# A change to a kernel

A Trainium2 kernel in raw Bass. Each change is traced through the code before it is run; then its result is given, and at the end why.

## The inputs

From the reference program:

~~~python
D_MODEL = 1024
BATCH = 1
SEQ = 512
DEPTH = 1
ATTN_HEADS = 8
ATTN_HEAD_DIM = 64
ATTN_V_DIM = 2 * ATTN_HEAD_DIM
ATTN_QBLOCK = 128
LAMBDA_BASE = 0.8
LAMBDA_SCALE = 0.6
LAMBDA_DECAY = 0.3
NUM_BUCKETS = 32
MAX_DISTANCE = 128
SSM_EXPAND = 2
D_INNER = SSM_EXPAND * D_MODEL
SSM_HEAD_DIM = 64
SSM_HEADS = D_INNER // SSM_HEAD_DIM
SSM_GROUPS = 8
SSM_HEADS_PER_GROUP = SSM_HEADS // SSM_GROUPS
D_STATE = 128
CONV_WIDTH = 4
SSM_CHUNK = 128
CONV_DIM = D_INNER + 2 * SSM_GROUPS * D_STATE
N_BRANCHES = 2
N_EXPERTS = 32
TOP_K = 4
D_EXPERT = D_MODEL
SWIGLU_LIMIT = 7.0
SWIGLU_ALPHA = 1.702
MOE_BLOCK = 128
RMS_EPS = 1e-6
SSM_EPS = 1e-5
Q_COLS = ATTN_HEADS * 2 * ATTN_HEAD_DIM
K_COLS = ATTN_HEADS * 2 * ATTN_HEAD_DIM
V_COLS = ATTN_HEADS * ATTN_V_DIM
Z_COLS = D_INNER
XBC_COLS = CONV_DIM
DT_COLS = SSM_HEADS
GATE_COLS = N_BRANCHES * D_MODEL
IN_COLS = Q_COLS + K_COLS + V_COLS + Z_COLS + XBC_COLS + DT_COLS + GATE_COLS
~~~

The reference program's inputs, by name, type and shape:

~~~text
x: float32 [1, 512, 1024]
g_mix: float32 [1, 1024]
w_in: float32 [1, 1024, 11296]
q_norm_g: float32 [1, 64]
k_norm_g: float32 [1, 64]
lambda_q1: float32 [1, 64]
lambda_k1: float32 [1, 64]
lambda_q2: float32 [1, 64]
lambda_k2: float32 [1, 64]
attn_sub_g: float32 [1, 128]
rel_bias: float32 [32, 8]
w_attn_o: float32 [1, 1024, 1024]
conv_w: float32 [1, 4, 4096]
conv_b: float32 [1, 4096]
dt_bias: float32 [1, 32]
a_log: float32 [1, 32]
d_skip: float32 [1, 32]
ssm_norm_g: float32 [1, 2048]
w_ssm_o: float32 [1, 2048, 1024]
w_out: float32 [1, 1024, 1024]
g_ffn: float32 [1, 1024]
w_router: float32 [1, 1024, 32]
b_router: float32 [1, 32]
w1: float32 [1, 32, 1024, 2048]
b1: float32 [1, 32, 2048]
w2: float32 [1, 32, 1024, 1024]
b2: float32 [1, 32, 1024]
~~~

## The kernel

This version passes the check below. Parts that the changes do not touch are left out, as marked.

~~~python
import math
from contextlib import ExitStack
import numpy as np
import concourse.bass as bass
from concourse import mybir
F32 = mybir.dt.float32
F32R = mybir.dt.float32r
I32 = mybir.dt.int32
U32 = mybir.dt.uint32
ALU = mybir.AluOpType
ACT = mybir.ActivationFunctionType
AX = mybir.AxisListType.X
P = 128
D = 1024
T = 512
KT = D // P
NT = T // P
HEADS = 8
# ... lines 19 to 24 left out
PIECES = 9
MRAW, MSPLIT = 3, 3
TILE_PIECES = 5
GRAW, GSPLIT = 2, 2
GSTEP = 2 * TILE_PIECES
GATES = (TILE_PIECES, TILE_PIECES + 1, 0, 1)
FIRST_PIECES = (2, 3, 4, 7, 8, 9, 10, 11)
def piece_count(i, m):
    return m + (3 if isinstance(i, int) and i == 0 and m < TILE_PIECES else 1)
def piece_ahead(i, m):
# ... lines 35 to 40 stand in the diff
E = 32
TOPK = 4
CAP, CS = 128, 64
# ... lines 44 to 48 left out
SMALL_ROWS = [(slice(32 * n, 32 * n + 32), slice(64 * (n % 2), 64 * (n % 2) + 32)) for n in range(4)]
EMPTY = 4096.0
STEP = ((1, 0), (1, 1), (1, 2), (1, 3), (2, 0), (1, 4), (1, 5), (2, 1), (1, 6), (1, 7), (2, 2), (2, 3))
FIRST2, LAST1 = STEP.index((2, 0)), STEP.index((1, 7))
# ... lines 53 to 60 left out
def added(kind, n):
    return sum(2 if k == "C" else 1 for k, _ in ADD_ORDER[:ADD_ORDER.index((kind, n)) + 1])
# ... lines 63 to 70 left out
def down_rows(k):
    o = k // 2 * 2 * P + k % 2
    return slice(o, o + 2 * P - 1, 2)
# ... lines 74 to 95 left out
class Signal:
    def __init__(self, sem, per_step=1, unit=1, base=0):
        self.sem, self.per_step, self.unit = sem, per_step, unit
        self.first = base + (1 if unit == 1 else 0)
    def at(self, step, k):
        assert k > 0 or self.first or not isinstance(step, int) or step > 0
        return step * (self.per_step * self.unit) + (k * self.unit + self.first)
# ... lines 103 to 105 left out
class Again:
    def __init__(self, sem, base):
        self.sem, self.base = sem, base
    def at(self, n):
        return self.base + n
class Chain:
    def __init__(self, sem, per_step=0):
        self.sem, self.per_step, self.base, self.n = sem, per_step, 0, 0
# ... lines 114 to 119 left out
        at = self.base + self.n
# ... lines 121 to 128 left out
        self.t, self.size, self.at = tensor, size, 0
    def reset(self, at=0):
        self.at = at
# ... lines 132 to 148 left out
def decoder_layer(nc, x, small, consts, onehot_rows, gffn, rel_bias, par, w_mix, w_dt, w_tail, w_rt, w1, w2, b12,
                  tok_ids, pads, out):
    with ExitStack() as ctx:
# ... lines 152 to 164 left out
        bank = [ctx.enter_context(nc.psum_tensor(f"bank{b}", [P, 512], F32)) for b in range(8)]
# ... lines 166 to 182 left out
        ident, tri, after, ones, block_ones = cn("ident"), cn("tri"), cn("after"), cn("ones"), cn("block")
# ... lines 184 to 253 left out
        piece_in = [sig(f"piece_in{n}", PIECES // MRAW, 16) for n in range(MRAW)]
        phi_ready, plo_ready = sig("phi_ready", PIECES), sig("plo_ready", PIECES)
# ... lines 256 to 266 left out
        m0_ready, m0_read = sig("m0_ready", 12), sig("m0_read", 12)
# ... lines 268 to 276 left out
        osq_ready, osum_ready, oroot_ready = sig("osq_ready"), sig("osum_ready"), sig("oroot_ready")
        dve_step, act_step = Chain(sem("dve_step")), Chain(sem("act_step"))
        dve_loop, act_loop = Chain(sem("dve_loop"), DVE_LINKS), Chain(sem("act_loop"), ACT_LINKS)
        graw_in = [sig(f"graw_in{n}", GSTEP // GRAW, 16) for n in range(GRAW)]
        ghi_ready, glo_ready, gpiece_used = (sig("ghi_ready", GSTEP), sig("glo_ready", GSTEP),
                                             sig("gpiece_used", GSTEP))
        mixhi_ready, mixlo_ready = sem("mixhi_ready"), sem("mixlo_ready")
        sigm_ready, attn_out_read, ssm_out_read = sig("sigm_ready", 4), sig("attn_out_read", 2), sig("ssm_out_read", 2)
        merged_ready, mhi_ready, mlo_ready = sig("merged_ready", 2), sig("mhi_ready", 2), sig("mlo_ready", 2)
        gffn_in, wrt_in, b12_in = Again(ident_in, 16), Again(wdt_in, 16), Again(small_in, 16)
        res_ready, wout_used, x1_ready = sem("res_ready"), sem("wout_used"), sem("x1_ready")
        x1T_ready, x1T_read, rstd_ready = Again(hT_banks, 2 * NT), Again(hT_read, 2 * NT), Again(rms_ready, NT)
        gw_ready, x1g_ready, h2_ready = Again(hlo_ready, NT), Again(hhi_ready, 2 * NT), Again(h_ready, NT)
        h2_out = [sem(f"h2_out{t}") for t in range(2)]
        logit_ready, mask_ready, pos_ready = sem("logit_ready"), sem("mask_ready"), sem("pos_ready")
        hot_ready, hot_used, table_ready, slots_ready = (sem("hot_ready"), sem("hot_used"), Again(dtp_ready, 1),
                                                         Again(dtp_read, 1))
        iota_ready, route_consts = Chain(sem("iota_ready")), sem("route_consts")
        total_ready, count_ready, order_ready, rank_ready, blocks_ready = (
            Again(dist_ready, 1), Again(cums_ready, 1), Again(dist_read, 1), Again(dt_ready, 1), Again(a_ready, 1))
# ... lines 297 to 301 left out
        first_in = [Again(consts_in, 64), Again(pick_in, 32), Again(dist_in, 32)]
# ... lines 303 to 315 left out
        fin_in = [Again(x_in[t], 32) for t in range(NT)]
# ... lines 317 to 320 left out
        mix_hi, mix_lo = parts("mix_hi", [P, 3 * KT, T], big_base, 8192), parts("mix_lo", [P, 3 * KT, T], keep_base, 0)
        mixT = keep[:, 0:12288].rearrange("p (a n) -> p a n", a=3 * KT)
        mergedT = keep[:, 12288:16384].rearrange("p (a n) -> p a n", a=KT)
        merged_lo = parts("merged_lo", [P, KT, T], keep_base, 12288)
        merged_hi = parts("merged_hi", [P, KT, T], big_base, 20480)
        graw = keep[:, 20480:20480 + GRAW * D].rearrange("p (s n) -> p s n", s=GRAW)
        wout_third, third_in = keep[:, 22528:22528 + D], Again(dist_out, 32)
        g_hi = [parts(f"g_hi{n}", [P, KT, P], keep_base, 16384 + 2 * D * n) for n in range(GSPLIT)]
        g_lo = [parts(f"g_lo{n}", [P, KT, P], keep_base, 16384 + 2 * D * n + D) for n in range(GSPLIT)]
        wout_spots = [(big_base, 2 * D * k) for k in range(6)] + [(keep_base, 16384), (keep_base, 16384 + 2 * D)]
        wout_hi = [parts(f"wout_hi{k}", [P, D], base, at) for k, (base, at) in enumerate(wout_spots)]
        wout_lo = [parts(f"wout_lo{k}", [P, D], base, at + D) for k, (base, at) in enumerate(wout_spots)]
# ... lines 333 to 337 left out
        x1_buf = keep[:, 0:4096].rearrange("p (a n) -> p a n", a=NT)
# ... lines 339 to 356 left out
        iota_i, mask, before, total = rt.take(NID).bitcast(I32), rt.take(NT, E), rt.take(NT, E), rt.take(E)
# ... lines 358 to 399 left out
        spare_used = [sig("spare_used0"), sig("spare_used1"),
                      Signal(z_ready.sem, base=HEADS * 4), Signal(sigz_ready.sem, base=HEADS * 4)]
        g_idx, s_idx = sb("g_idx", [CAP, 1], I32), sb("s_idx", [P, 1], I32)
        yb_idx, ys_idx = sb("yb_idx", [CAP, 1], I32), sb("ys_idx", [P, 1], I32)
        ybidx_ready, ysidx_ready = (Signal(conv_ready.sem, base=HEADS * 4),
                                      Signal(silu_ready.sem, base=HEADS * 4))
        bias_ready = sem("bias_ready")
        x_rows = x.rearrange("a s d -> (a s) d")
        with nc.Block() as block:
            def piece_of(p):
                return p if p < 3 else (p + 3 if p < 6 else p - 3)
            def steps_of_mixer(eng, body):
                with eng.Fori(0, HEADS - 1) as i:
                    body(i, True)
                body(HEADS - 1, False)
# ... lines 415 to 417 left out
            def _(sp):
                for n in range(GRAW):
                    sp.sem_inc(graw_in[n].sem, 2 * 16)
# ... lines 421 to 428 left out
                sp.dma_start(mraw[:, 0], w_mix[0, 0]).then_inc(piece_in[0].sem, 16)
                sp.dma_start(conv.rearrange("p a b -> p (a b)")[0:32, 0:HEADS], rel_bias).then_inc(dist_in, 16)
                sp.dma_start(conv[0:32, 2, 0:GL], onehot_rows).then_inc(dist_in, 16)
                sp.dma_start(dT.rearrange("p a b -> p (a b)")[:, 0:KT * SSM_H], w_dt).then_inc(wdt_in, 16)
                sp.dma_start(mraw[:, 1], w_mix[0, 1]).then_inc(piece_in[1].sem, 16)
# ... lines 434 to 440 left out
                sp.dma_start(mraw[:, 2], w_mix[0, 2]).then_inc(piece_in[2].sem, 16)
                def load(p):
                    sp.wait_ge(plo_ready.sem, plo_ready.at(0, p - MRAW + 1))
                    sp.dma_start(mraw[:, p % MRAW], w_mix[0, piece_of(p)]).then_inc(piece_in[p % MRAW].sem, 16)
                sp.wait_ge(dist_read, 1)
                sp.dma_start(dist_rows, conv[0:HEADS, 1, 0:GL]).then_inc(dist_out, 16)
# ... lines 447 to 455 left out
                with sp.Fori(0, HEADS - 1) as i:
                    for p in range(PIECES):
                        sp.wait_ge(plo_ready.sem, plo_ready.at(i + 1, p - MRAW + 1))
                        sp.dma_start(mraw[:, p % MRAW], w_mix[bass.ds(i + 1, 1), piece_of(p)].rearrange(
                            "a p n -> (a p) n")).then_inc(piece_in[p % MRAW].sem, 16)
# ... lines 461 to 464 left out
                for p, m in enumerate(GATES):
                    sp.wait_ge(plo_ready.sem, plo_ready.at(HEADS, p - MRAW + 1))
                    sp.dma_start(mraw[:, p % MRAW], w_tail[m]).then_inc(piece_in[p % MRAW].sem, 16)
                sp.dma_start(y_blocks[HEADS - 1], x_rows[0:2 * P, :]).then_inc(y_filled, 16)
                sp.wait_ge(proj_done.sem, proj_done.at(HEADS - 1, 10))
                sp.dma_start(first_raw, w_tail[2]).then_inc(graw_in[0].sem, 16)
                sp.wait_ge(ydiag_ready.sem, ydiag_ready.at(HEADS - 1, 4))
                sp.dma_start(graw[:, 1], w_tail[3]).then_inc(graw_in[1].sem, 16)
            @block.gpsimd
            def _(pool):
# ... lines 475 to 477 left out
                with pool.Fori(0, HEADS) as i:
# ... lines 479 to 490 left out
                    def make_xs(u):
                        pool.wait_ge(m0_read.sem, m0_read.at(i, u + 1))
# ... lines 493 to 509 left out
            def _(act):
# ... lines 511 to 513 left out
                act.sem_inc(ghi_ready.sem, len(GATES))
# ... lines 515 to 524 left out
                def high(t):
                    for half in range(2):
                        act.wait_ge(hT_read, 2 * t + half + 1)
                        r = (slice(None), slice(4 * half, 4 * half + 4), slice(t * P, (t + 1) * P))
                        act.activation(h_hi[r], hT[r], ACT.Copy).then_inc(hhi_ready, 1)
                def split(j, p):
                    act.wait_ge(piece_in[p % MRAW].sem, piece_in[p % MRAW].at(j, p // MRAW + 1))
                    apart(act, eps_ready)
                    if p >= 6:
                        act.wait_ge(proj_done.sem, proj_done.at(j, 0))
                        act.activation(vz_hi[:, (p - 6) * D:(p - 5) * D], mraw[:, p % MRAW], ACT.Copy).then_inc(
# ... lines 536 to 541 left out
                    act.activation(wm_hi[p % MSPLIT][:].rearrange("p a b -> p (a b)"), mraw[:, p % MRAW],
                                   ACT.Copy).then_inc(phi_ready.sem, 1)
# ... lines 544 to 590 left out
                def body(i, more):
# ... lines 592 to 595 left out
                    def squares(n):
# ... lines 597 to 599 left out
                        ch.link(act.activation(qk[:, n], proj_b[n][:], ACT.Copy))
# ... lines 601 to 605 left out
                    def take_vz(t):
# ... lines 607 to 612 left out
                        ch.link(act.activation(vz[:, t], proj_b[t % 2][:, 0:VZ], ACT.Copy))
# ... lines 614 to 617 left out
                    def take_xb(u):
                        act.wait_ge(m0_ready.sem, m0_ready.at(i, u + 1))
                        act.wait_ge(xs_ready.sem, xs_ready.at(i, 0))
                        act.activation(xb[:, u], m0_b[:, 0:3 * P], ACT.Copy).then_inc(m0_read.sem, 1)
# ... lines 622 to 633 left out
                    def take_diff(u, k):
# ... lines 635 to 637 left out
                        act.activation(dT[:, 0:u + 1, u * P:(u + 1) * P], src, ACT.Copy).then_inc(m0_read.sem, 1)
                    def norm_y(u, k):
                        act.wait_ge(y_ready.sem, y_ready.at(i, u + 1))
                        act.wait_ge(m0_ready.sem, m0_ready.at(i, k))
                        ch.link(act.activation(yn[:], ybuf, ACT.Square, accum_out=st[:, 16:17]))
# ... lines 643 to 648 stand in the diff
                        for j in range(2):
                            dst = ssmT[:, bass.ds(i * 2 + j, 1), u * P:(u + 1) * P].rearrange("p a b -> p (a b)")
                            ins = act.activation(dst, m0_b[:, j * P:(j + 1) * P], ACT.Copy,
                                                 scale=par_sb[:, bass.ds(i * NPAR + (20 + j), 1)])
                        ins.then_inc(m0_read.sem, 1)
# ... lines 654 to 699 left out
                    else:
                        act.wait_ge(graw_in[0].sem, graw_in[0].at(0, landed_raw(0, 2)))
# ... lines 702 to 707 stand in the diff
                    if more:
                        tap(i + 1, 2)
                    act.wait_ge(m1_ready.sem, m1_ready.at(i, 8))
# ... lines 711 to 716 stand in the diff
                    take_y(3, 12)
                    if more:
# ... lines 719 to 721 left out
            def _(dve):
                prime(dve, plo_ready, glo_ready, mlo_ready, conv_ready, z_ready, qk_ready, m1_read, logits_ready, max_ready, diff_ready, cbm_ready,
                      mix_ready, y_read, y_ready, attn_out_read, ssm_out_read, merged_ready, xl_ready,
                      al_ready, u_ready, act_ready, us_ready, acts_ready)
                dve.sem_inc(glo_ready.sem, len(GATES))
# ... lines 727 to 743 left out
                def low(t):
                    r = (slice(None), slice(None), slice(t * P, (t + 1) * P))
                    dve.wait_ge(hhi_ready, 2 * (t + 1))
                    dve.tensor_tensor(h_lo[r], hT[r], h_hi[r].bitcast(F32), ALU.subtract).then_inc(hlo_ready, 1)
                def split(j, p):
                    dve.wait_ge(phi_ready.sem, phi_ready.at(j, p + 1))
                    if p >= 6:
                        c = slice((p - 6) * D, (p - 5) * D)
# ... lines 752 to 754 left out
                    dve.tensor_tensor(lo, mraw[:, p % MRAW], hi.bitcast(F32), ALU.subtract).then_inc(plo_ready.sem, 1)
# ... lines 756 to 780 left out
                ch.link(dve.tensor_copy(conv[0:HEADS, 1, 0:GL], s_b[0][0:HEADS, 0:GL]))
                ch.link(dve.tensor_copy(far[:], s_b[1][:, 0:HEADS]))
                dve.memset(conv[0:HEADS, 1, 256:GL], NEG).then_inc(dist_read, 1)
# ... lines 784 to 792 left out
                ch.link(dve.tensor_tensor(eps[:, 2:3], lam_t[:, HD + 1:HD + 2], lam_t[:, HD:HD + 1], ALU.subtract))
# ... lines 794 to 808 left out
                dve.tensor_tensor(aa_lo, a_all[:], aa_hi.bitcast(F32), ALU.subtract).then_inc(after_ready, 1)
# ... lines 810 to 819 left out
                def body(i, more):
# ... lines 821 to 939 left out
                    else:
                        dve.wait_ge(ghi_ready.sem, ghi_ready.at(0, piece_count(0, 2)))
# ... lines 942 to 947 stand in the diff
                                             op1=ALU.mult).then_inc(m1_read.sem, 1)
                    if more:
# ... lines 950 to 954 left out
            def _(pe):
                prime(pe, proj_done, sums_ready, m0_ready, m1_ready, seg_ready, scores_ready, ydiag_ready, osum_ready,
                      gpiece_used, tx_ready, ta_ready, txs_ready, tas_ready)
                pe.sem_inc(gpiece_used.sem, len(GATES))
# ... lines 959 to 969 left out
                rb = conv.rearrange("p a b -> p (a b)")[0:32, 0:HEADS]
                pe.matmul(s_b[0][0:HEADS, 0:GL], rb, conv[0:32, 2, 0:GL], start=True, stop=True)
                pe.matmul(s_b[1][:, 0:HEADS], conv[0:32, 2, 0:1].to_broadcast([32, P]), rb,
# ... lines 973 to 990 left out
                def free_proj(j, use):
                    if isinstance(j, int) and j == HEADS and use >= 2:
                        if use == 2:
                            pe.wait_ge(decay_ready.sem, decay_ready.at(HEADS - 1, 4))
                        else:
                            pe.wait_ge(y_read.sem, y_read.at(HEADS - 1, 4))
                    elif use < 2:
                        pe.wait_ge(proj_read.sem, proj_read.at(j, 0))
                    elif use < 6:
# ... lines 1000 to 1002 left out
                def project(j, n, k0=0, k1=KT):
                    if k0 == 0:
                        free_proj(j, n)
                        pe.wait_ge(plo_ready.sem, plo_ready.at(j, n + 1))
                    hi, lo = wm_hi[n % MSPLIT], wm_lo[n % MSPLIT]
                    to = (*proj_b, seg_b, y_b)[n] if isinstance(j, int) and j == HEADS else proj_b[n % 2]
# ... lines 1009 to 1022 left out
                for n, m in enumerate((tri, after, ones)):
# ... lines 1024 to 1029 left out
                def body(i, more):
                    def project_vz(t):
                        free_proj(i, 6 + t)
                        pe.wait_ge(plo_ready.sem, plo_ready.at(i, PIECES))
# ... lines 1034 to 1040 left out
                    def turn_xb(u):
                        if u == 0:
                            pe.wait_ge(silu_ready.sem, silu_ready.at(i, 3))
                        pe.wait_ge(m0_read.sem, m0_read.at(i, u))
# ... lines 1045 to 1047 left out
                    def sum_squares(n):
                        pe.wait_ge(proj_read.sem, proj_read.at(i, n + 1))
                        if n == 0:
                            pe.wait_ge(oroot_ready.sem, oroot_ready.at(i, 0))
# ... lines 1052 to 1092 left out
                    def turn_diff(u, k):
                        pe.wait_ge(diff_ready.sem, diff_ready.at(i, u + 1))
                        pe.wait_ge(m0_read.sem, m0_read.at(i, k))
# ... lines 1096 to 1098 left out
                    def turn_y(u, k):
                        pe.wait_ge(yn_ready.sem, yn_ready.at(i, u + 1))
                        pe.wait_ge(m0_read.sem, m0_read.at(i, k))
# ... lines 1102 to 1146 left out
                    pe.wait_ge(m0_read.sem, m0_read.at(i, 10))
# ... lines 1148 to 1165 left out
            def place_of(j, kind, p):
                if isinstance(j, int) and j == NPAIR:
                    return LAST_ORDER.index((kind, p))
# ... lines 1169 to 1185 left out
            def overflow(eng, head, body, tail=None):
                eng.wait_ge(many_ready, 1)
                many = eng.value_load(blk_exp[0:1, NB:NB + 1], min_val=0, max_val=NOV)
                with eng.If(many > 0):
                    head()
                    with eng.Fori(0, NOV) as o:
                        with eng.If(o < many):
                            body(o)
                    if tail:
                        tail()
            def wout_raw(k):
                if k % 3 == 2:
                    return wout_third, third_in, third_in.at(16 * (k // 3 + 1))
                n = KT * TILE_PIECES // GRAW + k // 3 + 1
                return graw[:, k % 3], graw_in[k % 3], graw_in[k % 3].at(0, n)
            @block.sync
            def _(sp):
                sp.wait_ge(m1_read.sem, m1_read.at(HEADS, 0))
                for n, m in enumerate(FIRST_PIECES[:-GRAW]):
                    ahead = FIRST_PIECES[n + GRAW]
                    sp.wait_ge(glo_ready.sem, glo_ready.at(0, piece_count(0, m)))
                    sp.dma_start(graw[:, ahead % GRAW], w_tail[ahead]).then_inc(graw_in[ahead % GRAW].sem, 16)
                with sp.Fori(1, KT // 2) as i:
                    for m in range(GSTEP):
                        sp.wait_ge(glo_ready.sem, glo_ready.at(i, m + 1))
                        sp.dma_start(graw[:, m % GRAW], w_tail[bass.ds(i * GSTEP + (m + GRAW), 1)].rearrange(
                            "a p n -> (a p) n")).then_inc(graw_in[m % GRAW].sem, 16)
                N = KT * TILE_PIECES
                for k in range(GRAW, KT):
                    if k > GRAW:
                        sp.wait_ge(glo_ready.sem, glo_ready.at(0, N + k - GRAW))
                    dst, landed_, _n = wout_raw(k)
                    sp.dma_start(dst, w_tail[N + k]).then_inc(landed_.sem, 16)
                sp.wait_ge(gpiece_used.sem, gpiece_used.at(0, N - 2))
                for t in range(NT):
                    sp.dma_start(x1_buf[:, t], x_rows[t * P:(t + 1) * P, :]).then_inc(x_in[t], 16)
                sp.wait_ge(gpiece_used.sem, gpiece_used.at(0, N))
                sp.wait_ge(mlo_ready.sem, mlo_ready.at(0, KT))
                sp.dma_start(wrt_sb.rearrange("p a b -> p (a b)"), w_rt).then_inc(wrt_in.sem, 16)
                sp.dma_start(gcol, gffn[0:1, :].rearrange("a (k p) -> p (a k)", p=P),
# ... lines 1226 to 1229 left out
                sp.wait_ge(y_filled, 16 * HEADS)
                sp.wait_ge(glo_ready.sem, glo_ready.at(0, N + KT))
                for n in range(2):
                    r = slice(2 * E * n, 2 * E * n + E)
# ... lines 1234 to 1254 left out
                def freed(j, kind, p):
                    q = place_of(j, kind, p) - RAW
                    if q < 0 and isinstance(j, int) and j == 0:
# ... lines 1258 to 1262 left out
                    elif isinstance(j, int) and j == NPAIR:
# ... lines 1264 to 1270 left out
                    if before[0] == "B" and isinstance(n, int) and n == NPAIR:
# ... lines 1272 to 1281 left out
                def step(j, kind, e1, e2):
                    for p, (m, n) in enumerate(STEP):
# ... lines 1284 to 1318 left out
                def tail_ov():
                    sp.wait_ge(rows_out, 1)
                    for t in range(NT):
                        for h in range(2):
                            k = slice(2 * h, 2 * h + 2)
# ... lines 1324 to 1328 left out
                for t in range(NT):
                    sp.wait_ge(part_ready, tile_added(t))
                    sp.dma_start(out[t * P:(t + 1) * P, :], x1_buf[:, t]).then_inc(out_done, 16)
                sp.wait_ge(out_done, 16 * NT)
            @block.tensor
            def _(pe):
                def piece(i, m, to, x, start, stop):
                    pe.wait_ge(glo_ready.sem, glo_ready.at(i, piece_count(i, m)))
                    hi, lo = g_hi[m % GSPLIT], g_lo[m % GSPLIT]
# ... lines 1338 to 1344 stand in the diff
                                            stop=(stop and k == KT - 1 and w is lo))
                    ins.then_inc(gpiece_used.sem, 1)
                def tile(i, j):
                    m = j * TILE_PIECES
                    if not isinstance(i, int):
# ... lines 1350 to 1362 left out
                def residual(t, between):
                    if t >= 2:
                        pe.wait_ge(x1_ready, 2 * (t - 1))
                    if t == NT - 1:
                        for n in range(2 * KT):
# ... lines 1368 to 1375 left out
                            elif half:
# ... lines 1377 to 1380 left out
                    for k in range(KT):
                        pe.wait_ge(mlo_ready.sem, mlo_ready.at(0, k + 1))
                        pe.wait_ge(glo_ready.sem, glo_ready.at(0, KT * TILE_PIECES + k + 1))
# ... lines 1384 to 1393 left out
                def turn(t):
                    for half in range(2):
# ... lines 1396 to 1398 left out
                        for k in range(4):
                            c = (4 * half + k) * P
                            ins = pe.transpose(bank[4 + half][:, k * P:(k + 1) * P], x1_buf[:, t, c:c + P], ident)
# ... lines 1402 to 1423 left out
                def route(t, k):
                    if k == 1:
                        turn(t)
                    elif k == 3:
# ... lines 1428 to 1591 left out
                def spread_small(n):
                    t, c = n // 2, n % 2
                    r = slice(CS * c, CS * (c + 1))
# ... lines 1595 to 1632 left out
            def _(act):
                def split(i, m):
                    act.wait_ge(proj_done.sem, proj_done.at(HEADS, len(GATES)))
                    act.wait_ge(graw_in[m % GRAW].sem, graw_in[m % GRAW].at(i, landed_raw(i, m)))
                    act.activation(g_hi[m % GSPLIT][:].rearrange("p a b -> p (a b)"), graw[:, m % GRAW],
                                   ACT.Copy).then_inc(ghi_ready.sem, 1)
                def split_out(k, used):
                    of, landed_, n = wout_raw(k)
                    act.wait_ge(gpiece_used.sem, gpiece_used.at(0, used))
                    act.wait_ge(landed_.sem, n)
                    act.activation(wout_hi[k][:], of, ACT.Copy).then_inc(ghi_ready.sem, 1)
                def ahead(i, m):
                    if isinstance(i, int) and i > 0 and m + GSPLIT >= GSTEP:
                        split_out(m + GSPLIT - GSTEP, KT * TILE_PIECES - 3)
                        return
                    act.wait_ge(gpiece_used.sem, gpiece_used.at(i, piece_count(i, m)))
                    n = piece_ahead(i, m)
                    act.wait_ge(graw_in[n % GRAW].sem, graw_in[n % GRAW].at(i, landed_raw(i, n)))
# ... lines 1651 to 1666 stand in the diff
                        for g in range(2):
                            act.wait_ge(attn_out_read.sem if g == 0 else ssm_out_read.sem,
                                        (attn_out_read if g == 0 else ssm_out_read).at(i, j))
                            if isinstance(i, int) and i == 0:
                                of = (seg_b, y_b)[g] if j == 0 else bank[g]
                                act.wait_ge(proj_done.sem, proj_done.at(HEADS, GATES.index(m + g) + 1))
                                act.activation(sg[:, g], of[:], ACT.Sigmoid).then_inc(sigm_ready.sem, 1)
                            else:
                                act.wait_ge(gpiece_used.sem, gpiece_used.at(i, m + g + 1))
                                act.activation(sg[:, g], bank[g][:], ACT.Sigmoid).then_inc(sigm_ready.sem, 1)
                                ahead(i, m + g)
                        for n in (3, 4) if isinstance(i, int) and i == j == 0 else (2, 3, 4):
                            ahead(i, m + n)
                        if isinstance(i, int) and i == KT // 2 - 1 and j == 1:
                            for k in range(2, 6):
                                split_out(k, KT * TILE_PIECES - (3 if k < 4 else 2))
                        act.wait_ge(merged_ready.sem, merged_ready.at(i, j + 1))
                        apart(act, eps_ready)
                        r = (slice(None), bass.ds(2 * i + j, 1), slice(None))
                        act.activation(merged_hi[r].rearrange("p a b -> p (a b)"),
                                       mergedT[r].rearrange("p a b -> p (a b)"), ACT.Copy).then_inc(mhi_ready.sem, 1)
                body(0)
                with act.Fori(1, KT // 2 - 1) as i:
                    body(i)
                body(KT // 2 - 1)
                N = KT * TILE_PIECES
                for k in range(6, KT):
                    split_out(k, N)
                ch = act_step
                ch.start(act)
                act.preload_act_table_set("natural_log_exp_and_others")
                for t in range(NT):
                    act.wait_ge(x1_ready, 2 * (t + 1))
                    ms = st[:, 20 + t:21 + t]
                    ch.link(act.activation(square_out, x1_buf[:, t], ACT.Square, accum_out=ms))
# ... lines 1702 to 1706 left out
                    act.activation(h2, h2, ACT.Copy, scale=ms).then_inc(h2_ready.sem, 1)
                    act.wait_ge(h2_ready.sem, h2_ready.at(t + 1))
                    act.dma_start(h2_rows[t * P:(t + 1) * P, :], h2).then_inc(h2_out[t % 2], 16)
                    if t == 1:
                        act.wait_ge(bias_scaled, 4)
                        for r in (0, 2 * E):
                            act.activation(bias_hl[r:r + E, :], b12_raw[r:r + E, :], ACT.Copy).then_inc(bias_hi_ready, 1)
                ch.end()
                def split_at(u, s, r, count):
                    act.wait_ge(raw_in[r], count * 16)
                    if not isinstance(u, int) or u >= SPLIT:
                        act.wait_ge(b_used, u - SPLIT + 1)
                    act.activation(w_hi[:, s], raw[r], ACT.Copy).then_inc(hi_ready, 1)
# ... lines 1720 to 1723 left out
                def take_x_b(b):
                    for half in range(2):
                        act.wait_ge(tx_ready.sem, tx_ready.at(b, half + 1))
                        act.activation(x_hi[:, 4 * half:4 * half + 4, 0:CAP], turned(half), ACT.Copy).then_inc(
                            xh_ready.sem, 1)
                def take_x_s(b):
                    act.wait_ge(txs_ready.sem, txs_ready.at(b, 1))
                    act.activation(x_s.rearrange("p a b -> p (a b)"), bank[6][:], ACT.Copy).then_inc(xsm_ready.sem, 1)
# ... lines 1732 to 1740 left out
                def take_act_b(b):
                    for half in range(2):
                        act.wait_ge(ta_ready.sem, ta_ready.at(b, half + 1))
                        act.activation(a_hi[:, 4 * half:4 * half + 4, 0:CAP], turned(half), ACT.Copy).then_inc(
                            ah_ready.sem, 1)
                def take_act_s(b):
                    act.wait_ge(tas_ready.sem, tas_ready.at(b, 1))
                    act.activation(a_s.rearrange("p a b -> p (a b)"), bank[7][:], ACT.Copy).then_inc(as_ready.sem, 1)
                def take_y_b(b, stored):
                    act.wait_ge(b_used, b * 12 + 12)
                    if not isinstance(b, int) or b > 0:
                        act.wait_ge(yout_b.sem, yout_b.at(stored, 0))
                    for c in range(2):
                        act.activation(y_rows[:, c * 512:(c + 1) * 512], bank[4 + c][0:CAP], ACT.Copy).then_inc(
                            yrow_ready.sem, 1)
                def take_y_s(b):
                    act.wait_ge(s_used, b * 12 + 12)
                    if not isinstance(b, int) or b > 0:
                        act.wait_ge(yout_s.sem, yout_s.at(b, 0))
                    act.activation(y_s, bank[4][:], ACT.Copy).then_inc(yrows_ready.sem, 1)
                def step_s(j, more):
                    take_act_b(j)
                    if not isinstance(j, int) or j > 0:
# ... lines 1764 to 1784 left out
                for n in range(SPLIT):
                    act.wait_ge(first_in[n].sem, first_in[n].at(16))
                    act.activation(w_hi[:, n], first[n], ACT.Copy).then_inc(hi_ready, 1)
# ... lines 1788 to 1815 left out
            def _(dve):
                def split(i, m):
                    dve.wait_ge(ghi_ready.sem, ghi_ready.at(i, piece_count(i, m)))
                    if isinstance(i, int) and i * GSTEP + m >= KT * TILE_PIECES:
                        k = i * GSTEP + m - KT * TILE_PIECES
                        hi, lo = wout_hi[k][:], wout_lo[k][:]
                    else:
                        hi, lo = (w[m % GSPLIT][:].rearrange("p a b -> p (a b)") for w in (g_hi, g_lo))
                    of = wout_raw(m)[0] if isinstance(i, int) and i == KT // 2 else graw[:, m % GRAW]
# ... lines 1825 to 1839 stand in the diff
                        r = (slice(None), bass.ds(2 * i + j, 1), slice(None))
                        merged = mergedT[r].rearrange("p a b -> p (a b)")
                        if not isinstance(i, int) or i > 0:
                            for n in (0, 1, 2):
                                split(i, m + n + GSPLIT)
                        elif j:
                            split(i, piece_ahead(i, m + 2))
                        dve.wait_ge(gpiece_used.sem, gpiece_used.at(i, piece_count(i, m + 2)))
                        dve.wait_ge(sigm_ready.sem, sigm_ready.at(i, 2 * j + 1))
                        dve.tensor_tensor(L[:, 0], bank[2][:], sg[:, 0], ALU.mult).then_inc(attn_out_read.sem, 1)
                        for n in (3, 4):
                            split(i, piece_ahead(i, m + n))
                        if isinstance(i, int) and i == KT // 2 - 1 and j == 1:
                            for k in range(2, 6):
                                split(KT // 2, k)
                        dve.wait_ge(gpiece_used.sem, gpiece_used.at(i, piece_count(i, m + 4)))
                        dve.wait_ge(sigm_ready.sem, sigm_ready.at(i, 2 * j + 2))
                        dve.tensor_tensor(L[:, 1], bank[3][:], sg[:, 1], ALU.mult).then_inc(ssm_out_read.sem, 1)
                        dve.wait_ge(attn_out_read.sem, attn_out_read.at(i, j + 1))
                        dve.wait_ge(ssm_out_read.sem, ssm_out_read.at(i, j + 1))
                        dve.tensor_tensor(merged, L[:, 0], L[:, 1], ALU.add).then_inc(merged_ready.sem, 1)
                        dve.wait_ge(mhi_ready.sem, mhi_ready.at(i, j + 1))
                        dve.tensor_tensor(merged_lo[r].rearrange("p a b -> p (a b)"), merged,
                                          merged_hi[r].rearrange("p a b -> p (a b)").bitcast(F32),
                                          ALU.subtract).then_inc(mlo_ready.sem, 1)
                body(0)
                with dve.Fori(1, KT // 2 - 1) as i:
                    body(i)
                body(KT // 2 - 1)
                for k in range(6, KT):
                    split(KT // 2, k)
                dve.wait_ge(route_consts, 1)
                ch = dve_step
                ch.start(dve)
                iota_e = cn("iota_e")
                mif16 = mif.rearrange("p t k -> p (t k)")
                def residual(t):
                    dve.wait_ge(x_in[t], 32)
                    for half in range(2):
                        dve.wait_ge(res_ready, t + 1 + (half if t == NT - 1 else 0))
                        c = slice(half * 512, (half + 1) * 512)
                        dve.tensor_tensor(x1_buf[:, t, c], bank[2 * (t % 2) + half][:], x1_buf[:, t, c],
# ... lines 1882 to 1889 left out
                def choose(t):
                    n = slice(TOPK * t, TOPK * (t + 1))
# ... lines 1892 to 1906 left out
                    elif t:
                        dve.tensor_tensor(total, before[:, t], mask[:, t], ALU.add).then_inc(total_ready.sem, 1)
                def find_places(t):
                    n = slice(TOPK * t, TOPK * (t + 1))
# ... lines 1911 to 1936 left out
                for t in range(1, NT):
# ... lines 1938 to 1941 left out
                    if t == 1:
                        for n, r in enumerate((0, 2 * E)):
                            dve.wait_ge(bias_hi_ready, 1 + n)
                            dve.tensor_tensor(bias_hl[r + E:r + 2 * E, :], b12_raw[r:r + E, :],
                                          bias_hl[r:r + E, :].bitcast(F32), ALU.subtract).then_inc(bias_ready, 1)
# ... lines 1947 to 1954 left out
                table_out(bank[7][0:CAP, 0:E], slice(0, E), slots_ready.sem)
# ... lines 1956 to 1961 left out
                dve.tensor_tensor(wgt, mv[:, :, 0:TOPK], mv[:, :, 0:1].to_broadcast([P, NT, TOPK]),
                                  ALU.subtract).then_inc(wgt_ready, 1)
# ... lines 1964 to 1970 left out
                def split_at(u, s, r):
                    dve.wait_ge(hi_ready, u + 1)
                    dve.tensor_tensor(w_lo[:, s], raw[r], w_hi[:, s].bitcast(F32), ALU.subtract).then_inc(lo_ready, 1)
# ... lines 1974 to 1977 left out
                def low(b, hi, lo, ready, done):
                    for half in range(2):
                        k = slice(4 * half, 4 * half + 4)
                        dve.wait_ge(ready.sem, ready.at(b, half + 1))
                        dve.tensor_tensor(lo[:, k, 0:CAP], turned(half), hi[:, k, 0:CAP].bitcast(F32),
                                          ALU.subtract).then_inc(done.sem, 1)
# ... lines 1984 to 2019 left out
                def add_spread(n):
# ... lines 2021 to 2023 left out
                    dve.tensor_tensor(x1_buf[:, t, c], bank[SPREAD[n]][:], x1_buf[:, t, c], ALU.add).then_inc(part_ready, 1)
# ... lines 2025 to 2087 left out
                for n in range(SPLIT):
# ... lines 2089 to 2091 left out
                    dve.tensor_tensor(w_lo[:, n], first[n], w_hi[:, n].bitcast(F32), ALU.subtract).then_inc(lo_ready, 1)
# ... lines 2093 to 2174 left out
            def _(pool):
# ... lines 2176 to 2238 left out
                pool.wait_ge(gpiece_used.sem, gpiece_used.at(KT // 2, 0))
# ... lines 2240 to 2251 left out
                for t in range(NT):
# ... lines 2253 to 2255 left out
                    pool.tensor_tensor(h2_buf[:, t % 2], x1_buf[:, t], gffn_sb, ALU.mult).then_inc(x1g_ready.sem, 1)
# ... lines 2257 to 2375 left out
~~~

## The check

Each version is built for the chip and then run in the instruction-level simulator with its race detector on. The run must end, and the outputs must be finite and agree with the reference within bounds. A version can fail by a data race, a semaphore race, a deadlock, NaN or inf, wrong values, a read of memory that it has not written, or a refusal by the build. The simulator fills memory that was never written with NaN and refuses most reads of bytes that still belong to an earlier tile.

## Change 1, to the kernel above

~~~diff
--- before.py
+++ after.py
@@ -35,6 +35,8 @@
     if isinstance(i, int) and i == 0:
         return FIRST_PIECES[FIRST_PIECES.index(m) + GSPLIT]
     return m + GSPLIT
+MIX_ORDER = (0, 1, 2, 4, 5, 6, 7, 3, 8, 9, 10, 11)
+MIX_EARLY = 7
 def landed_raw(i, m):
     return m // GRAW + (2 if isinstance(i, int) and i == 0 and m < TILE_PIECES else 1)
 NPAR = 22
@@ -643,6 +645,10 @@
                         ch.link(act.activation(st[:, 16:17], st[:, 16:17], ACT.Ln, bias=eps[:, 1:2], scale=1.0 / GW))
                         ch.link(act.activation(st[:, 16:17], st[:, 16:17], ACT.Exp, scale=-0.5))
                         act.activation(yn[:], ybuf, ACT.Copy, scale=st[:, 16:17]).then_inc(yn_ready.sem, 1)
+                    def mix_high(a, b):
+                        for n in MIX_ORDER[a:b]:
+                            act.activation(mix_hi[:, 2 * n:2 * n + 2], mixT[:, 2 * n:2 * n + 2], ACT.Copy).then_inc(
+                                mixhi_ready, 1)
                     def take_y(u, k):
                         act.wait_ge(m0_ready.sem, m0_ready.at(i, k))
                         apart(act, eps_ready)
@@ -702,6 +708,8 @@
                         act.wait_ge(proj_done.sem, proj_done.at(i, 10))
                         act.activation(g_hi[0][:].rearrange("p a b -> p (a b)"), first_raw, ACT.Copy).then_inc(
                             ghi_ready.sem, 1)
+                        act.wait_ge(plo_ready.sem, plo_ready.at(HEADS, len(GATES)))
+                        mix_high(0, 3)
                     take_diff(3, 10)
                     take_y(2, 11)
                     norm_y(3, 11)
@@ -711,6 +719,8 @@
                     act.activation(sq[:, 0], m1_b[:], ACT.Square).then_inc(osq_ready.sem, 1)
                     if more:
                         split(i + 1, 5)
+                    else:
+                        mix_high(3, MIX_EARLY)
                     act.wait_ge(osum_ready.sem, osum_ready.at(i, 1))
                     ch.link(act.activation(sq[:, 1], s_b[0][:], ACT.Ln, bias=eps[:, 0:1], scale=1.0 / P))
                     act.activation(sq[:, 1], sq[:, 1], ACT.Exp, scale=-0.5).then_inc(oroot_ready.sem, 1)
@@ -942,6 +952,11 @@
                         dve.tensor_tensor(g_lo[0][:].rearrange("p a b -> p (a b)"), first_raw,
                                           g_hi[0][:].rearrange("p a b -> p (a b)").bitcast(F32),
                                           ALU.subtract).then_inc(glo_ready.sem, 1)
+                        for n, p in enumerate(MIX_ORDER[0:MIX_EARLY]):
+                            rows_ = (slice(None), slice(2 * p, 2 * p + 2))
+                            dve.wait_ge(mixhi_ready, n + 1)
+                            dve.tensor_tensor(mix_lo[rows_], mixT[rows_], mix_hi[rows_].bitcast(F32),
+                                              ALU.subtract).then_inc(mixlo_ready, 1)
                     dve.wait_ge(oroot_ready.sem, oroot_ready.at(i, 1))
                     dve.scalar_tensor_tensor(out=attnT[:, bass.ds(i, 1), :].rearrange("p a b -> p (a b)"),
                                              in0=m1_b[:], scalar=sm("subg"), in1=sq[:, 1], op0=ALU.mult,
@@ -1338,7 +1353,7 @@
                     x_hi_, x_lo_ = (h_hi, h_lo) if x is None else (mix_hi, mix_lo)
                     for k in range(KT):
                         if isinstance(i, int) and m < TILE_PIECES and k % 2 == 0:
-                            pe.wait_ge(mixlo_ready, (x + k) // 2 + 1)
+                            pe.wait_ge(mixlo_ready, MIX_ORDER.index((x + k) // 2) + 1)
                         for w, v in ((hi, x_hi_), (hi, x_lo_), (lo, x_hi_)):
                             ins = pe.matmul(bank[to][:], w[:, k], v[:, (x or 0) + k],
                                             start=(start and k == 0 and w is hi and v is x_hi_),
@@ -1651,16 +1666,14 @@
                     act.activation(g_hi[n % GSPLIT][:].rearrange("p a b -> p (a b)"), graw[:, n % GRAW],
                                    ACT.Copy).then_inc(ghi_ready.sem, 1)
                 def split_mix(a, b):
-                    for n in range(a, b):
+                    for n in MIX_ORDER[a:b]:
                         act.activation(mix_hi[:, 2 * n:2 * n + 2], mixT[:, 2 * n:2 * n + 2], ACT.Copy).then_inc(
                             mixhi_ready, 1)
-                act.wait_ge(plo_ready.sem, plo_ready.at(HEADS, len(GATES)))
                 act.wait_ge(m1_read.sem, m1_read.at(HEADS, 0))
-                split_mix(0, KT)
+                split_mix(MIX_EARLY, MIX_EARLY + 1)
                 split(0, 3)
-                split_mix(KT, KT + 2)
+                split_mix(MIX_EARLY + 1, 3 * KT // 2)
                 ahead(0, 2)
-                split_mix(KT + 2, 3 * KT // 2)
                 def body(i):
                     for j in range(2):
                         m = j * TILE_PIECES
@@ -1825,15 +1838,15 @@
                     dve.tensor_tensor(lo, of, hi.bitcast(F32), ALU.subtract).then_inc(glo_ready.sem, 1)
                 def split_mix(a, b):
                     for n in range(a, b):
-                        r = (slice(None), slice(2 * n, 2 * n + 2))
+                        p = MIX_ORDER[n]
+                        r = (slice(None), slice(2 * p, 2 * p + 2))
                         dve.wait_ge(mixhi_ready, n + 1)
                         dve.tensor_tensor(mix_lo[r], mixT[r], mix_hi[r].bitcast(F32), ALU.subtract).then_inc(
                             mixlo_ready, 1)
-                split_mix(0, KT)
+                split_mix(MIX_EARLY, MIX_EARLY + 1)
                 split(0, 3)
-                split_mix(KT, KT + 2)
+                split_mix(MIX_EARLY + 1, 3 * KT // 2)
                 split(0, 4)
-                split_mix(KT + 2, 3 * KT // 2)
                 def body(i):
                     for j in range(2):
                         m = j * TILE_PIECES
~~~

### Trace

1. The diff, hunk by hunk.
 - `MIX_ORDER` and `MIX_EARLY = 7` are new constants.
 - ACT mixer gains `mix_high(a, b)`: it reads `mixT`, writes `mix_hi` and increments `mixhi_ready`.
 - ACT's last head waits `plo_ready.at(HEADS, 4)`, then runs `mix_high(0, 3)`. After the `sq[:, 0]` square it runs `mix_high(3, 7)`.
 - DVE's last head gains seven subtractions into `mix_lo`, before the `oroot_ready` wait.
 - PE `piece` maps its `mixlo_ready` count through `MIX_ORDER.index`.
 - ACT's second part drops the `plo_ready` wait, splits index 7, then `split(0, 3)`, then indices 8 to 11, then `ahead(0, 2)`.
 - DVE's second part does the same with `p = MIX_ORDER[n]`.

2. Coverage of the permutation. `(0,1,2,4,5,6,7,3,8,9,10,11)` names each of 12 pairs once. ACT issues indices 0..2, 3..6, 7, 8..11, and DVE issues 0..6, 7, 8..11. Both `mixhi_ready` and `mixlo_ready` end at 12, each incremented by one engine in list order. Count n+1 therefore always means that pair `MIX_ORDER[n]` is done.

3. PE's count. With x = 0, k = 0, 2, 4, 6 gives pairs 0, 1, 2, 3 and waits 1, 2, 3, 8. With x = 8, pairs 4..7 wait 4..7. With x = 16, pairs 8..11 wait 9..12. Each wait is index + 1, so it covers its own pair. The second tile (m ≥ 5) carries no wait, but on PE it follows the first tile's pieces, which have waited up to 12.

4. Is the early data complete? `mixT` has 24 blocks of 512. `ssmT` has two blocks a head (`bass.ds(i * 2 + j, 1)`) and `attnT` one (`bass.ds(i, 1)`). If attention comes first (the slicing line is not printed), pairs 0..2 are attention heads 0..5, pair 3 is heads 6 and 7, and pair 4 + i is SSM head i. The seven early pairs then need attention heads 0..5 and SSM heads 0..3. All are written before body 7. Pair 3, which needs head 7, is index 7, and ACT takes it only after `m1_read.at(HEADS, 0)`.

5. Ordering of the DVE `attnT` writes before the ACT read. Head 5 is written at the end of DVE's body 5. ACT reads after `plo_ready.at(HEADS, 4)`, an increment DVE makes well after that, and VectorE is a strict FIFO. The increment is attached to a later VectorE instruction, and a whole body 6 lies between.

6. In-place subtraction. `mix_lo` sits at keep offset 0, the same bytes as `mixT`. DVE overwrites pair p after `mixhi_ready` n+1, so ACT's read of that pair has completed. No later head writes blocks of these seven pairs: head 7 writes attention block 7 (pair 3) and SSM blocks 14 and 15 (pair 11), both outside the set.

7. Destination bytes. `mix_hi` starts at big 8192 and each pair takes 1024 words. Pairs 0..2 take 8192..11263, 3072 words, exactly the size of three `mraw` slots, and the wait before them is the one saying that the last raw piece has been subtracted. That suggests `mraw` lies there. Pairs 4..7 take 12288..16383 and are written after `m1_ready.at(i, 8)`. The owner of those bytes is in left-out lines, so whether a head-7 operand such as `yn` or `sq` lives there is undecided.

8. Can the early `plo_ready` wait hang? It needs ACT's own `split(HEADS, 3)` and DVE's matching one. For ordinary heads ACT's piece 5 comes later than this point, so pieces 0..3 plausibly come earlier. DVE's place for piece 3 is in left-out lines. SP loads all four gate pieces before its `proj_done.at(HEADS - 1, 10)` wait, and ACT has already passed `graw_in[0]`, fed after that wait. The loads are therefore issued.

9. DVE's new loop against ACT. DVE waits for `mixhi_ready` 7 where it formerly waited next for `oroot_ready`. ACT issues `mix_high(3, 7)` before the activations that raise `oroot_ready`. Everything ACT needs to get there was already needed for that signal. PE's `osum` needs `osq_ready`, raised before `mix_high(3, 7)`. No cycle arises.

10. Second part, for a hang. ACT runs index 7 (count 8), `split(0, 3)`, indices 8..11 (count 12), then `ahead(0, 2)`, which waits for PE to finish piece 2. Piece 2 needs `mixlo_ready` up to 8, which DVE gives before anything else there. DVE's `split(0, 4)` waits for the `ahead(0, 2)` result and comes last. This runs through.

11. Bytes of pairs 8..11. Indices 8..11 still follow `split(0, 3)`, whose `proj_done.at(HEADS, 4)` wait shows the last gate projection complete. Pairs 10 and 11 formerly also followed `gpiece_used`. Between those two points PE adds only piece 2, which reads `g_hi[0]`, `g_lo[0]` and the mix buffers, so no old reader of big 18432..20479 shows up on the printed lines.

12. Same-engine read after write on pair 11. ACT's `take_y(3, 12)` writes the last columns of SSM head 7. Formerly ACT read them after a `gpiece_used` round trip that passed through `mixhi_ready`. Now it has waited on `m1_read`, `proj_done` and `graw_in[1]`, none visibly dependent on `take_y(3, 12)`. Is the read stale? Five activations lie between: index 7, `split(0, 3)`, and pairs 8, 9 and 10. The Trainium skill measures stale same-engine reads between consecutive VectorE operations and says one intervening operation removes them; for ScalarE it names the adjacent accumulator case. The data should be right. Whether the race detector demands a semaphore here is not settled by the printed lines, so this stays a real risk.

13. Operand legality. The new activations and subtractions have the same form as the old `split_mix` ones. Those were SBUF operands on 128 partitions, with `mix_hi[...].bitcast(F32)` on the read. `mix_hi`, `mix_lo` and `mixT` are defined before the block, and `rows_` hides no other name.

14. Weighing. Counts, permutation, data readiness and wait order close on printed lines. Three things stay open: the owner of big 12288..16383, DVE's place for gate piece 3, and the pair 11 read in step 12, which would appear as a data race. The riskiest new access is the `mix_hi` write of pairs 4..7 inside head 7, guarded by `act.wait_ge(m1_ready.sem, m1_ready.at(i, 8))`. The forecast is that the version passes, with a data race as the leading alternative.

Verdict before the run: it passes the check (chance of passing: 62 in 100).

### Result

The version failed with a data race.

~~~text
PsumBankConflict: PSUM bank conflict (core 0): Activation READ(bank2) and the earlier PE WRITE(bank2) both use PSUM bank 2, partitions 0-31, and nothing orders them: the earlier instruction is PE instruction #2704 and engine Activation is only synchronized with PE instructions through #2685.
Prior Instruction I-4017 :  PE Matmult wait:S[mixlo_ready]>=2 out=[dt.float32@bank2_set:[[512, 128], [1, 512]]] in=[dt.float32r@mix_hi_62_set+1024:[[12288, 128], [1, 512]], dt.float32r@g_hi0_66_set+256:[[1024, 128], [1, 128]]] start_tensor_calc=False stop_tensor_calc=False tile_size=(128, 128) tile_position=(0, 0) 
Current Instruction I-1246 : ACT Activation wait:S[osum_ready]>=9 out=[dt.float32@keep_set+20992:[[23552, 128], [1, 512]]] in=[dt.float32@bank2_set:[[512, 128], [1, 512]], dt.float32@eps_set:[[4, 128], [1, 1]], 0.0078125, 0] func=ActivationFunctionType.Ln  update:S[act_loop]++1
~~~

## Trying a fix

The message's prior instruction is PE's matmul of piece 2 into `bank[2]`, at `mixlo_ready` 2 (k = 2). The current one is ACT's `Ln` of `s_b[0]`, also bank 2, at `osum_ready` 7 + 2 = 9: the last head. Formerly the first `mixlo_ready` count followed ACT's `m1_read` wait, hence that read. The new DVE loop raises counts 1 to 7 before the `oroot_ready` wait, so PE may overwrite the sums first. PE needs its own order after `Ln`. `m1_read.at(HEADS, 0)` follows `oroot_ready`, which follows the linked `Ln`; waiting before the second part's pieces restores the old edge and leaves the early splits in place. Pair 11 (step 12) lost its `gpiece_used` edge likewise, so ACT waits for `take_y(3, 12)` through `m0_read`.

~~~diff
--- before.py
+++ after.py
@@ -1348,4 +1348,5 @@
             @block.tensor
             def _(pe):
+                pe.wait_ge(m1_read.sem, m1_read.at(HEADS, 0))
                 def piece(i, m, to, x, start, stop):
                     pe.wait_ge(glo_ready.sem, glo_ready.at(i, piece_count(i, m)))
@@ -1671,4 +1672,5 @@
                             mixhi_ready, 1)
                 act.wait_ge(m1_read.sem, m1_read.at(HEADS, 0))
+                act.wait_ge(m0_read.sem, m0_read.at(HEADS, 0))
                 split_mix(MIX_EARLY, MIX_EARLY + 1)
                 split(0, 3)
~~~

PE cannot start piece 2 until DVE has used the root that ACT computed from bank 2, so the conflict closes. Neither wait should hang: PE has issued the last head's sums, and ACT has issued all twelve `m0_read` increments of that head. The owner of big 12288..16383, written early by pairs 4..7, likely has no later reader, but left-out lines could still hide a second race. A pass is likelier than not. Chance of passing: 80 in 100.

The patched version passed the check.

With the two waits together the check found no race or deadlock; neither was tested alone, so the need for the `m0_read` wait is unproven, and the patched version was not run on a chip. The bank fault is cured. For bank 2 alone the wait comes one DVE multiply later than needed, since `oroot_ready.at(HEADS, 0)` already follows the `Ln`. The multiply also reads `m1_b`, whose bank is not printed. The early splits stay. The forecast's "likely has no later reader" is a guess at left-out lines.

## Why change 1 failed

The rule is in the Trainium skill's PSUM page: two engines that use one bank and quadrant must be ordered. Before the change the `mixlo_ready` count carried that order through its producers' own waits, although its name speaks only of the mix data. A chip is exposed too: an overlap raises `PSUM_COLLISION` and mostly gives wrong reads, and an early first matmul also overwrites the sums before they are read.

The trace in hindsight. No step named a PSUM bank. Step 3 rightly showed that each `mixlo_ready` count covers its own pair, but did not ask what else the wait had carried. Step 9 looked at the moved loop only for a cycle ("No cycle arises"), and step 10 judged piece 2 only for a hang. Step 14 then said that wait order closed on printed lines, and called the `mix_hi` write of pairs 4..7 the riskiest new access. The lost order was not among its three open points.

The map of `s_b` is not printed, but the question could be asked: piece 2 writes the bank later read as `bank[2][:]`, and its old waits led back through `m1_read` to `oroot_ready`. With that edge gone, the last-head readers of the mixer's banks had to be checked against this write.

Step 12's concern about `take_y(3, 12)` and pair 11 was a separate one. "The data should be right" leaned on a VectorE measurement for ScalarE. The patched version waits for `m0_read.at(HEADS, 0)` before ACT's second-part splits, so it is free of that concern.

To carry over. When increments of a semaphore move earlier, list what every waiter used to learn from the count through the producers' own waits, including the last reader of each PSUM bank that the waiter then overwrites. Proving that the count still covers its own data is not enough.
